# A change to a kernel

A Trainium2 kernel in raw Bass. Each change is traced through the code before it is run; then its result is given, and at the end why.

## The inputs

From the reference program:

~~~python
D_MODEL = 1024
BATCH = 1
SEQ = 1024
DEPTH = 2
GRID_W = 64
CTX_LEN = 256
D_MIX = 1024
HEAD_DIM = 64
EPS = 1e-6
A_GROUPS = 4
A_WIDTH = A_GROUPS * HEAD_DIM
CHUNK = 128
B_HEADS = 8
B_KV_HEADS = 2
B_GROUP = B_HEADS // B_KV_HEADS
B_WIDTH = B_HEADS * HEAD_DIM
B_KV_WIDTH = B_KV_HEADS * HEAD_DIM
Q_BLOCK = 128
ATTN_SCALE = HEAD_DIM ** -0.5
ROPE_THETA = 10000.0
HALF_ROT = HEAD_DIM // 2
ROPE_FREQS = HALF_ROT // 2
C_HEADS = 4
C_WIDTH = C_HEADS * HEAD_DIM
M_CHUNK = 128
F_BIAS_LO = 3.0
F_BIAS_HI = 6.0
SPLIT_SIZES = (A_WIDTH, A_WIDTH, A_WIDTH,
               B_WIDTH, B_KV_WIDTH, B_KV_WIDTH, B_WIDTH,
               C_WIDTH, C_WIDTH, C_WIDTH, C_WIDTH, C_WIDTH, 4 * C_HEADS)
D_IN = 3 * A_WIDTH + 2 * B_WIDTH + 2 * B_KV_WIDTH + 5 * C_WIDTH + 4 * C_HEADS
DEPTH_2 = 1
GLA_HEADS = 4
GLA_DK = 128
GLA_DV = 256
GLA_RANK = 16
GLA_TAU = 16.0
GLA_CHUNK = 64
GLA_QK = GLA_HEADS * GLA_DK
GLA_V = GLA_HEADS * GLA_DV
RET_HEADS = 4
RET_DK = 128
RET_DV = 256
def setup_inputs(seed=0):
    out = dict(first_inputs(seed))
    for name, value in second_inputs(seed + 1).items():
        if name != "x":
            out[name + "_2"] = value
    return out
def setup_inputs(seed=0):
    import zlib
    import numpy as np
    out = dict(_drawn_inputs(seed))
    spreads = {}
    factors = {'b_s': 8.0,
     'g_q': 8.0,
     'g_k': 8.0,
     'g_head': 5.52,
     'b_router_group_2': 3.547,
     'b_router_expert_2': 3.763}
    for name, (base, spread) in spreads.items():
        noise = np.random.default_rng([zlib.crc32(name.encode()), seed]).standard_normal(out[name].shape)
        drawn = base * np.exp(spread * noise) if base else spread * noise
        out[name] = __import__('jax').numpy.asarray(drawn.astype(out[name].dtype))
    for name, factor in factors.items():
        out[name] = (out[name] * factor).astype(out[name].dtype)
    return out
~~~

## The kernel

This version passes the check below. Parts that the changes do not touch are left out, as marked.

~~~python
from contextlib import ExitStack
import numpy as np
import concourse.bass as bass
from concourse import mybir
F32 = mybir.dt.float32
I32 = mybir.dt.int32
U32 = mybir.dt.uint32
ALU = mybir.AluOpType
ACT = mybir.ActivationFunctionType
AX = mybir.AxisListType.X
NC_T = 2
NL_T = 8
# ... lines 13 to 24 left out
        self.sem, self.step, self.n, self.at, self.counted = sem, step, 0, {}, False
    def by(self, *key):
        self.n += self.step
        assert self.at.setdefault(key, self.n) == self.n, key
        return self.sem, self.step
    def of(self, *key):
        return self.sem, (self.at[key] if self.counted else self.at.get(key, 1))
# ... lines 32 to 53 left out
def mid(ap, n):
    p, m = ap.shape
    return ap.unsqueeze(1).broadcast_to([p, n, m])
# ... lines 57 to 59 left out
        ins = e.matmul(out, l, r, start=(i == 0), stop=(i == n - 1))
    return ins
def turn(e, pairs, idn):
    for o, i in pairs:
        ins = e.transpose(o, i, idn)
    return ins
def tile(t):
    return slice(t * 128, (t + 1) * 128)
def half(g):
    return slice(g * 512, (g + 1) * 512)
# ... lines 70 to 87 left out
    before = None
# ... lines 89 to 92 left out
        before = u
    next(before, None)
    next(before, None)
def program(nc, I, out):
    with ExitStack() as ctx:
# ... lines 98 to 106 left out
        def signal(name, step=1):
# ... lines 108 to 116 left out
        P = [psum[:, i, :] for i in range(8)]
# ... lines 118 to 133 left out
        al = Arena(arena)
        ident, ones, sel4, bsel, small = al(128), al(128), al(4, 128), al(128), al(64)
# ... lines 136 to 166 left out
        proj, turned, prod = signal("pe_projected"), signal("pe_turned"), signal("pe_multiplied")
        acop, aexp, arst = signal("a_copied"), signal("a_exponentials"), signal("a_rstd")
        vsta, vcop, vmul = signal("v_statistics"), signal("v_copied"), signal("v_products")
        gmul = signal("g_products")
        const_in, stage_in = landed("constants_landed"), landed("stage_constants_landed")
# ... lines 172 to 187 left out
        def sp_setup(e):
            for dst, src in ((ident, I["k_ident"]),
# ... lines 190 to 193 left out
                e.dma_start(dst, src).then_inc(*const_in.by(const_in.n))
# ... lines 195 to 241 left out
        def v_ada_mod(e, n, g, bank):
            dst = (MODs[0], MODs[1], MOD2)[n]
# ... lines 244 to 246 left out
        al.at = top
# ... lines 248 to 333 left out
        al.at = keep
# ... lines 335 to 349 left out
        def pe_gm(e, l):
# ... lines 351 to 354 left out
            for p in range(NT // 2 + 1):
# ... lines 356 to 368 left out
                if p:
                    for t in gm_pair(l, p - 1):
                        x_ = vu[:, t % 4, :]
# ... lines 372 to 378 left out
        def a_gm(e, l):
            for p in range(NT // 2 + 1):
# ... lines 381 to 400 left out
                if p < NT // 2:
                    for t in (2 * p, 2 * p + 1):
                        e.wait_ge(*proj.of("gm1", l, t))
                        e.activation(KV[:, t, :], P[t % 2][:, 256:512], ACT.Copy).then_inc(*acop.by("kv", l, t))
                        if t in tiles_of(l):
# ... lines 406 to 411 left out
                            e.activation(vu[:, t % 4, :], P[2 + t % 2], ACT.Copy).then_inc(*acop.by("gmx", l, t))
        def v_gm_tile(e, l, t):
            x_ = vu[:, t % 4, :]
# ... lines 415 to 424 left out
            e.tensor_tensor(t1, t1, x_, ALU.mult).then_inc(*vmul.by("gmarg", l, t))
# ... lines 426 to 474 left out
        al.at = keep
# ... lines 476 to 487 left out
        def qk_parts(t, kind):
            n = 2 if kind == "k" else 8
            x_ = KV[:, t, 0:128] if kind == "k" else qs[:, t % 4, :]
            y_, z_, st = t1b[:, t % 2, 0:64 * n], t2b[:, t % 2, 0:64 * n], stb[:, t % 2, 0:n]
# ... lines 492 to 522 left out
        def a_qk(e, l):
            def norm(t, kind):
                n, x_, y_, z_, st = qk_parts(t, kind)
# ... lines 526 to 528 left out
            for p in range(NT // 2 + 1):
                ts, before = (2 * p, 2 * p + 1), (2 * p - 2, 2 * p - 1)
                if p < NT // 2:
                    for t in ts:
                        if t in tiles_of(l):
# ... lines 534 to 536 left out
                            e.activation(qs[:, t % 4, :], P[t % 2], ACT.Copy).then_inc(*acop.by("q", l, t))
                if p:
                    for t in before:
                        e.wait_ge(*turned.of("k", l, t))
                        e.activation(kT[:, :, tile(t)], P[2 + t % 2][:, 0:256].rearrange("p (g t) -> p g t", g=2),
                                     ACT.Copy).then_inc(*acop.by("kT", l, t))
# ... lines 543 to 559 left out
        def g_qk(e, l):
            def part(t, kind):
                n, x_, y_, z_, st = qk_parts(t, kind)
# ... lines 563 to 566 left out
                e.tensor_tensor(y_, x_, x_, ALU.mult).then_inc(*gmul.by("sq", l, t, kind))
# ... lines 568 to 584 left out
        def v_qk(e, l):
            e.wait_ge(*stage_in.of("qk", l))
            def part(t, kind):
                n, x_, y_, z_, st = qk_parts(t, kind)
# ... lines 589 to 664 left out
        al.at = mark
# ... lines 666 to 697 left out
        def pe_att(e, l):
# ... lines 699 to 703 left out
            def turn_P(u, g):
                take(g % 2)
                n = att_tiles(l, u) * 128
                turn(e, [(P[5 + g % 2][:, tile(2 * j + r)], Pm[:, u % 2, r * n + (2 * g + j) * 128:r * n + (2 * g + j + 1) * 128])
                         for j in range(2) for r in range(2)], ident).then_inc(*turned.by("P", l, u, g))
                bank_free[g % 2] = copied_P(l, u, g)
            def turn_values(u):
                e.wait_ge(*acop.of("values", l, u))
                take(1)
                turn(e, [(P[6][:, 0:128], Of[:, u % 2, :])], ident).then_inc(*turned.by("values", l, u))
                bank_free[1] = vmul.of("att", l, u)
            for u in range(len(units) + 2):
                if u < len(units):
# ... lines 717 to 720 left out
                    for r, a_, b_ in score_parts(l, u):
# ... lines 722 to 725 left out
                        if (r, b_) in ((0, T), (0, n - 256), (1, 256)) or n < T:
                            ins.then_inc(*prod.by("scores", l, u, r, b_))
# ... lines 728 to 760 left out
        def v_att(e, l):
            units = att_units(l)
            for u in range(len(units) + 2):
# ... lines 764 to 778 left out
                if 0 < u <= len(units):
                    for g in range(3, att_tiles(l, u - 1) // 2):
                        e.wait_ge(*turned.of("P", l, u - 1, g))
                        e.tensor_copy(PT[:, half(g)], P[5 + g % 2]).then_inc(*vcop.by("PT", l, u - 1, g))
# ... lines 783 to 797 left out
        def a_att(e, l):
            units = att_units(l)
            for u in range(len(units) + 1):
                if u:
                    for g in range(min(3, att_tiles(l, u - 1) // 2)):
                        e.wait_ge(*turned.of("P", l, u - 1, g))
                        e.activation(PT[:, half(g)], P[5 + g % 2], ACT.Copy).then_inc(*acop.by("PT", l, u - 1, g))
# ... lines 805 to 807 left out
                        e.wait_ge(*turned.of("P", l, u - 2, att_tiles(l, u - 2) // 2 - 1))
# ... lines 809 to 812 left out
                if u:
# ... lines 814 to 817 left out
                    e.activation(Of[:, v % 2, :], P[7][:, 0:128], ACT.Copy).then_inc(*acop.by("values", l, v))
        al.at = keep
# ... lines 820 to 825 left out
        al.at = top
# ... lines 827 to 868 left out
        def pe_ml_keys(e, l, t):
# ... lines 870 to 875 left out
            turn(e, [(P[4 + i][:, tile(j)], kc[:, t, tile(j)]) for j in range(2)], ident).then_inc(*turned.by("mlk", l, t))
        def a_ml(e, l):
            for t in range(NT + 1):
                if t < NT:
# ... lines 880 to 887 left out
                    e.activation(graw[:, i, :], P[2 + i][:, 0:256], ACT.Copy).then_inc(*acop.by("mlg", l, t))
# ... lines 889 to 893 left out
            for t in range(NT):
                e.wait_ge(*proj.of("ml4", l, t))
                e.activation(kc[:, t, :], P[t % 2][:, 0:256], ACT.Copy, scale=0.125).then_inc(*acop.by("mlk", l, t))
# ... lines 897 to 1099 left out
        def v_step(e, l, d, n):
            c, cs, full, full1 = step_of(l, d, n)
            p0, p1, pO = P[4 * d:4 * d + 3]
            pr, s_ = (p0, p1), scst[:, d, :]
# ... lines 1104 to 1136 left out
            if full:
# ... lines 1138 to 1143 left out
                if second(d, n) is None:
                    e.tensor_tensor(H3, n3[:, :, 0:64], bc(s_[:, 0:4], 64), ALU.mult).then_inc(*vmul.by("h", l, d, n))
# ... lines 1146 to 1152 left out
            if full and second(d, n) is not None:
                e.wait_ge(*gmul.of("sq", l, d, n))
                vo.seq(e, e.tensor_reduce(s_[:, 4:8], sqb[:, d, :].rearrange("p (h n) -> p h n", h=4), AX, ALU.add))
                e.tensor_scalar(s_[:, 4:8], s_[:, 4:8], 1.0 / 64, 1e-6, ALU.mult, ALU.add).then_inc(*vsta.by("hn", l, d, n))
        def a_step(e, l, d, n):
# ... lines 1158 to 1167 left out
            if full and second(d, n) is not None:
                s_ = scst[:, d, 4:8]
                e.wait_ge(*vsta.of("hn", l, d, n))
                ao.seq(e, e.activation(s_, s_, ACT.Ln))
                e.activation(s_, s_, ACT.Exp, scale=-0.5).then_inc(*arst.by("hn", l, d, n))
        def g_step(e, l, d, n):
# ... lines 1174 to 1181 left out
            if full and second(d, n) is not None:
                e.wait_ge(*vmul.of("h", l, d, n))
                if n and second(d, n - 1) is not None and full1:
                    e.wait_ge(*vsta.of("hn", l, d, n - 1))
                e.tensor_tensor(sqb[:, d, :], HF[:, c, :], HF[:, c, :], ALU.mult).then_inc(*gmul.by("sq", l, d, n))
            yield
            if full and second(d, n) is not None:
                H3 = HF[:, c, :].rearrange("p (h n) -> p h n", h=4)
                e.wait_ge(*arst.of("hn", l, d, n))
# ... lines 1191 to 1202 left out
        al.at = top
        yT = al(8, T)
        al.at = keep
# ... lines 1206 to 1259 left out
        def v_gate_diag(e, l, n):
            for q in range(2):
# ... lines 1262 to 1264 left out
                e.tensor_tensor(dg[:, q], mid(ident, 4), bc(cols, 128), ALU.mult).then_inc(*vsta.by("gate_row", l, n, q))
        def a_gate_rows(e, l, n):
            for q in range(2):
                e.wait_ge(*prod.of("gate_row", l, n, q))
                e.activation(gtr[:, gates_of(l)[n], half(q)], grow_bank(n, q), ACT.Copy).then_inc(*acop.by("gate_row", l, n, q))
# ... lines 1270 to 1282 left out
        def a_row(e, key, dst, n, banks):
            for j in range(n):
                e.wait_ge(*prod.of(*key, j))
                e.activation(dst[:, tile(j)], banks[j % len(banks)][:, 0:128], ACT.Copy).then_inc(*acop.by(*key, j))
# ... lines 1287 to 1341 left out
        def a_out(e, l):
# ... lines 1343 to 1348 left out
            def stats(key, t, src, s_):
# ... lines 1350 to 1352 left out
                e.activation(sqo, src, ACT.Square, accum_out=s_).then_inc(*arst.by(key + "s", l, t))
            def root(key, t, s_):
                e.wait_ge(*vsta.of(key, l, t))
                ao.seq(e, e.activation(s_, s_, ACT.Ln))
                e.activation(s_, s_, ACT.Exp, scale=-0.5).then_inc(*arst.by(key, l, t))
# ... lines 1358 to 1391 left out
        def v_out(e, l):
# ... lines 1393 to 1397 left out
            def mean(key, t, s_):
                e.wait_ge(*arst.of(key + "s", l, t))
                e.tensor_scalar(s_, s_, 1.0 / 1024, 1e-6, ALU.mult, ALU.add).then_inc(*vsta.by(key, l, t))
# ... lines 1401 to 1406 left out
            else:
                for u in range(NC_T):
                    s_ = sso[:, 1, u:u + 1]
                    mean("nin", u, s_)
                    e.wait_ge(*arst.of("nin", l, u))
                    e.tensor_scalar(Y[:, u, :], Y[:, u, :], s_, None, ALU.mult).then_inc(*vmul.by("norm", l + 1, u))
# ... lines 1413 to 1447 left out
        al.at = top
        xnT_2 = al(8, T)
        mask_at = al.at - 1024
        lmask, AF = al(8, 128), al(8)
        work = al.at
        OT, Yc = al(8, 1024), al(8, 1024)
# ... lines 1454 to 1457 left out
        al.at = work
        BF, BB, VT, KT, QT = [0, 0], [0, 0], [0, 0], [0, 0], [0, 0]
# ... lines 1460 to 1463 left out
        E, KF, KDF, KDB, WLR = al(T), al(2, 128), al(2, 128), al(2, 128), al(2, 128)
# ... lines 1465 to 1484 left out
        def due(g, slots, after=0):
            return [(h, i) for h in range(4) for i, s in enumerate(slots) if SLOTS * h + s + after == g]
        def due_next(g, slots, after=0):
# ... lines 1488 to 1501 left out
        def sp_gla_const(e):
# ... lines 1503 to 1508 left out
            e.dma_start(lmask, I["k_lmask"]).then_inc(*stage_in.by("lmask"))
            for t in tiles_of(1):
                e.wait_ge(*stored[t % 2].of(1, t))
        def sp_gla(e):
# ... lines 1513 to 1527 left out
            e.dma_start(OT[:, 0:6, :], OTD).then_inc(*ot_in.by("gla"))
# ... lines 1529 to 1539 left out
        def pe_lr_turn(e, t):
# ... lines 1541 to 1543 left out
            turn(e, [(P[3][0:32, 128:256], lrs[:, t % 2, :])], ident).then_inc(*turned.by("lr", t))
        def a_lr(e, t):
# ... lines 1546 to 1548 left out
            e.activation(lrs[:, t % 2, :], P[3][:, 0:32], ACT.Copy).then_inc(*acop.by("lr", t))
        def a_lr_turned(e, t):
            e.wait_ge(*turned.of("lr", t))
            e.activation(LRT[0:32, tile(t)], P[3][0:32, 128:256], ACT.Copy).then_inc(*acop.by("lrT", t))
        def pe_gla_z(e, h, i):
            d, n = divmod(i, 3)
            a_, b_ = COLS3[n]
# ... lines 1556 to 1561 left out
            e.matmul(P[6][:, 0:b_ - a_], WLR[0:32, d, :], LRT[0:32, a_:b_], start=True, stop=True).then_inc(*proj.by("z", h, i))
# ... lines 1563 to 1581 left out
        def v_gla_decay(e, h, i):
            d, n = divmod(i, 3)
            b_ = (BF, BB)[d][h % 2]
# ... lines 1585 to 1589 left out
            for c in range(5 * n - 5, 5 * n):
                v_, e_ = b_[:, tile(c)], E[:, tile(c)]
                if d:
                    v_, e_ = v_[:, ::-1], e_[:, ::-1]
# ... lines 1594 to 1600 left out
        def a_gla_end(e, h, i):
            b_, order = BB[h % 2], back_order()
# ... lines 1603 to 1636 left out
        def pe_gla_turn(e, h, f):
            t, b = back_order()[f], tile_bank(f)
            e.wait_ge(*acop.of("gla", h, f))
            turn(e, [(b[:, tile(1)], tmb[:, f % 2, 128:256])] +
                 ([(b[:, tile(0)], tmb[:, f % 2, 0:128])] if t >= NC_T else []), ident).then_inc(*turned.by("gla", h, f))
# ... lines 1642 to 1656 left out
        def pe_gla_kdb(e, h, n):
# ... lines 1658 to 1661 left out
            turn(e, [(P[5][:, 0:128], E[:, tile(c)])], ident).then_inc(*turned.by("kdb", h, n))
        def a_gla_kdb(e, h, n):
            e.wait_ge(*turned.of("kdb", h, n))
            e.activation(KDB[:, n % 2, :], P[5][:, 0:128], ACT.Copy).then_inc(*acop.by("kdb", h, n))
# ... lines 1666 to 1669 left out
        def v_gla_back(e, h, n):
            c, dst = back_order()[n], back_state(h, n + 1)
            e.wait_ge(*prod.of("back", h, n))
            if n == 0:
                e.tensor_copy(dst, P[5][:, 256:512]).then_inc(*vsta.by("back", h, n))
# ... lines 1675 to 1678 left out
        def a_gla_forth_end(e, h, c):
            b_ = BF[h % 2]
# ... lines 1681 to 1691 left out
        def pe_gla_kdf(e, h, c):
# ... lines 1693 to 1699 left out
            turn(e, [(P[4][:, 0:128], KF[:, c % 2, :])], ident).then_inc(*turned.by("kdf", h, c))
        def a_gla_kdf(e, h, c):
            e.wait_ge(*turned.of("kdf", h, c))
            e.activation(KDF[:, c % 2, :], P[4][:, 0:128], ACT.Copy).then_inc(*acop.by("kdf", h, c))
# ... lines 1704 to 1706 left out
        def v_gla_forth(e, h, c):
            dst = Sf[:, (c + 1) % 2, :]
            e.wait_ge(*prod.of("forth", h, c))
            if c == 0:
                e.tensor_copy(dst, P[4][:, 256:512]).then_inc(*vsta.by("forth", h, c))
# ... lines 1712 to 1780 left out
        def v_gla_scores(e, h, s):
            hf, n = s // 8, s % 8 - 1
            ac3 = gla_half(h, hf)[4]
            if n < 0:
                e.wait_ge(*prod.of("diagonal", h, hf))
                if not (h or hf):
                    e.wait_ge(*stage_in.of("lmask"))
# ... lines 1788 to 1818 left out
        def a_gla_gate(e, h, c):
            if c % 2 == 0:
# ... lines 1821 to 1823 left out
                e.activation(gz, P[6].rearrange("p (a b) -> p a b", a=2), ACT.Copy).then_inc(*acop.by("gg", h, (c - NC_T) // 2))
# ... lines 1825 to 1880 left out
        def pe_gla_out_turn(e, h, c):
# ... lines 1882 to 1885 left out
            turn(e, [(P[4][:, tile(j)], tm[:, c % 2, tile(j)]) for j in range(2)], ident).then_inc(*turned.by("gla_o", h, c))
        def a_gla_out(e, h, c):
            ts, i = tile(c - NC_T), c % 2
            e.wait_ge(*turned.of("gla_o", h, c))
            if h < 3:
                dst = ost[:, i, :].rearrange("p (j t) -> p j t", j=2)
                if h or c >= NC_T + 2:
                    e.wait_ge(*(ot_out[i].of(h, c - 2) if c >= NC_T + 2 else ot_out[i].of(h - 1, NT - 2 + i)))
            else:
                dst = OT[:, 6:8, ts]
                for j in range(2):
                    e.wait_ge(*ot_out[j].of(2, NT - 2 + j))
            e.activation(dst, P[4][:, 0:256].rearrange("p (j t) -> p j t", j=2), ACT.Copy).then_inc(*acop.by("gla_o", h, c))
# ... lines 1899 to 1996 left out
        al.at = ret_work
# ... lines 1998 to 2049 left out
        al.at = ret_work
# ... lines 2051 to 2131 left out
        def v_ret_in(e, h):
            order = back_order()
            vo.seq(e, e.memset(Sfr[:, 0, :], 0.0))
            for p in range(NT + 1):
# ... lines 2136 to 2139 left out
                if NC_T <= p < NT:
# ... lines 2141 to 2143 left out
                    e.tensor_tensor(ty.rearrange("p (a d) -> p a d", a=2), tmr[:, i, :].rearrange("p (a d) -> p a d", a=2),
                                    mid(rope2[:, i, 0:128], 2), ALU.mult).then_inc(*vsta.by("ret_rope", h, p))
# ... lines 2146 to 2222 left out
        def pe_ret_turn(e, h, c):
# ... lines 2224 to 2227 left out
            turn(e, [(P[6 + i][:, tile(j)], tmr[:, i, tile(j)]) for j in range(2)], ident).then_inc(*turned.by("ret_o", h, c))
# ... lines 2229 to 2257 left out
        def v_ret_out(e, h):
            e.wait_ge(*stage_in.of("ret", h))
            v_ret_scores(e, h, NC_T)
            for c in range(NC_T, NT):
                i = c % 2
                g_, o_, s1, s2 = ggr[:, i, :], tmr[:, i, :], rst2[:, 4 * i:4 * i + 1], rst2[:, 4 * i + 1:4 * i + 2]
# ... lines 2264 to 2266 left out
                v_logsig(e, g_, P[5][:, 0:256], g_).then_inc(*vsta.by("ret_gate", h, c))
                e.wait_ge(*aexp.of("ret_gates", h, c))
                e.tensor_tensor(g_, P[5][:, 0:256], g_, ALU.mult).then_inc(*vmul.by("ret_gate", h, c))
# ... lines 2270 to 2279 left out
                e.scalar_tensor_tensor(o_, o_, s2, g_, ALU.mult, ALU.mult).then_inc(*vmul.by("ret_o", h, c))
        def a_ret_turn(e, h, c):
            e.wait_ge(*turned.of("ret_o", h, c))
            e.activation(OT[:, 2 * h:2 * h + 2, tile(c - NC_T)], P[6 + c % 2][:, 0:256].rearrange("p (j t) -> p j t", j=2),
                         ACT.Copy).then_inc(*acop.by("ret_oT", h, c))
        def a_ret_out(e, h):
            for c in range(NC_T, NT):
# ... lines 2287 to 2296 left out
                e.activation(o_, P[2 + i][:, 0:256], ACT.Copy, accum_out=s1).then_inc(*acop.by("ret_o", h, c))
# ... lines 2298 to 2334 left out
        al.at = ret_work
        gtr2, xr2, sq2, ss2 = al(1024), al(2, 1024), al(1024), al(NL_T)
        dgs["gate_row2"] = al(2, 128)
        XO = xnT_2.rearrange("p k t -> p (k t)")[:, 0:8192].rearrange("p (t n) -> p t n", t=8)
        gtr3 = xnT_2.rearrange("p k t -> p (k t)")[:, 8192:9216]
        def sp_out2(e):
            load_w(e, ("out2", 0), I["w_out2"][0], 512, proj.of("merge_m", "br", 0, 7))
# ... lines 2342 to 2355 stand in the diff
            e.wait_ge(*acop.of("gate_row2", 7))
            for t in range(NL_T):
                for h in range(2):
                    if t >= 4:
                        e.wait_ge(*(vcop if h else acop).of("y2", t - 4))
                    turn(e, [(P[2 * (t % 4) + h][:, tile(j)], Yc[:, t, tile(4 * h + j)]) for j in range(4)], ident
# ... lines 2362 to 2368 stand in the diff
                            e.wait_ge(*vmul.of("out2g", t - 2, g))
                        else:
# ... lines 2371 to 2383 stand in the diff
            for t in range(NL_T):
                e.wait_ge(*turned.of("y2", t, 0))
                for j in range(4):
                    ins = e.activation(OT[:, j, tile(t)], P[2 * (t % 4)][:, tile(j)], ACT.Copy)
                ins.then_inc(*acop.by("y2", t))
            for t in range(NL_T + 1):
                if t:
# ... lines 2391 to 2397 stand in the diff
                    s_ = ss2[:, t:t + 1]
                    e.wait_ge(*vmul.of("out2x", t, 1))
                    if t:
                        e.wait_ge(*arst.of("out2s", t - 1))
                    e.activation(sq2, XO[:, t, :], ACT.Square, accum_out=s_).then_inc(*arst.by("out2s", t))
                    e.wait_ge(*vsta.of("out2", t))
                    ao.seq(e, e.activation(s_, s_, ACT.Ln))
                    e.activation(s_, s_, ACT.Exp, scale=-0.5).then_inc(*arst.by("out2", t))
        def v_out2(e):
            v_row(e, ("gate_row2",), MOD2[:, 16:24, 0], 8)
# ... lines 2408 to 2412 left out
            e.wait_ge(*acop.of("gate_row2", 7))
            for t in range(NL_T + 1):
                if t < NL_T:
                    for g in range(2):
                        e.wait_ge(*proj.of("out2", t, g))
                        e.tensor_tensor(XO[:, t, half(g)], P[2 * (t % 2) + g], gtr2[:, half(g)], ALU.mult
                                        ).then_inc(*vmul.by("out2g", t, g))
                        e.wait_ge(*rows_in[t % 2].of("res2", t))
                        e.wait_ge(*vmul.of("out2g", t, g))
                        e.tensor_tensor(XO[:, t, half(g)], XO[:, t, half(g)], xr2[:, t % 2, half(g)], ALU.add
                                        ).then_inc(*vmul.by("out2x", t, g))
                if t:
# ... lines 2425 to 2431 stand in the diff
                    s_ = ss2[:, t:t + 1]
                    e.wait_ge(*arst.of("out2s", t))
                    e.tensor_scalar(s_, s_, 1.0 / 1024, 1e-6, ALU.mult, ALU.add).then_inc(*vsta.by("out2", t))
# ... lines 2435 to 2448 stand in the diff
        sl = sel4.rearrange("p a b -> p (a b)")
        s8, ints = sl[:, 0:96].rearrange("p (a b) -> p a b", a=12), sl[:, 96:264].bitcast(I32)
        sidx, gidx, widx, base = ints[:, 0:32], ints[:, 32:64], ints[:, 64:96], ints[:, 96:168]
        w12, eps = s8[:, 9:11, :], sl[:, 272:273]
# ... lines 2453 to 2455 left out
        def sp_route(e):
            e.dma_start(br, I["b_router"].partition_broadcast(128)).then_inc(*stage_in.by("b_router"))
            e.dma_start(rev, I["k_rev"]).then_inc(*stage_in.by("k_rev"))
            e.dma_start(tri, I["k_tri"]).then_inc(*stage_in.by("k_tri"))
            e.dma_start(iota, I["k_iota"]).then_inc(*stage_in.by("k_iota"))
# ... lines 2461 to 2476 stand in the diff
            e.matmul(b[:, 0:256], ones, PS[:, 0:8, :].rearrange("p t x -> p (t x)"), start=False, stop=True)
            ins = e.matmul(b[:, 256:288], ones, PS[:, 8, :], start=True, stop=True)
            ins.then_inc(*prod.by("ranks"))
            e.wait_ge(*vsta.of("gate_row3"))
            for j in range(8):
                ins = e.matmul(P[6 + j // 4][:, tile(j % 4)], ones, dg3[:, j, :], start=True, stop=True)
            ins.then_inc(*prod.by("gate_row3"))
            e.wait_ge(*vmul.of("slots"))
            for n in range(16):
# ... lines 2486 to 2494 stand in the diff
            e.activation(s8[:, 8, :], s8[:, 8, :], ACT.Exp).then_inc(*aexp.by("second"))
            e.wait_ge(*prod.of("gate_row3"))
# ... lines 2497 to 2503 stand in the diff
                    for a in range(m):
                        ins = e.memset(dst[:, i, :].rearrange("p (a b) -> p a b", b=m)[:, :, a], float(at[i][a]))
            ins.then_inc(*gmul.by("places"))
# ... lines 2507 to 2509 left out
            go.seq(e, e.tensor_tensor(dl, dl, rb, ALU.subtract))
            e.wait_ge(*stage_in.of("route"))
            for j in range(2):
                e.tensor_scalar(tk[:, j, :], tokid, 1.0 + 1024 * j, None, ALU.add)
            e.tensor_scalar(thr, iota[:, 0:16], 64.0, 64.0, ALU.mult, ALU.add).then_inc(*gmul.by("tables"))
        def v_weights(e):
            def step(ins):
                vo.seq(e, ins)
            e.wait_ge(*aexp.of("gx"))
# ... lines 2519 to 2525 left out
        def v_route(e):
            def step(ins):
                vo.seq(e, ins)
            def pick_first(oh, val, vmax, n, r_, t_):
                step(e.tensor_tensor(oh, val, bc(vmax, n), ALU.is_equal))
                step(e.tensor_tensor(oh, oh, mid(r_, 8), ALU.mult))
                step(e.tensor_reduce(t_, oh, AX, ALU.max))
# ... lines 2533 to 2545 stand in the diff
            e.tensor_tensor(gx, gl, bc(s8[:, 0, :], 4), ALU.subtract).then_inc(*vsta.by("gx"))
            step(e.tensor_scalar(go_, go_, -1.0, 1e30, ALU.add, ALU.mult))
            em4 = em.rearrange("p t (g x) -> p (t g) x", g=4)
            el4 = em2.rearrange("p t (g x) -> p (t g) x", g=4)
            step(e.tensor_copy(em2, el))
            step(e.tensor_tensor(em4, el4, bc(go_.rearrange("p t g -> p (t g)"), 8), ALU.add))
            step(e.tensor_reduce(s8[:, 4, :], em, AX, ALU.max))
            pick_first(oh1, em, s8[:, 4, :], 32, rev[:, 4:36], s8[:, 5, :])
            step(e.scalar_tensor_tensor(em2, oh1, -3e30, em, ALU.mult, ALU.add))
            step(e.tensor_reduce(s8[:, 6, :], em2, AX, ALU.max))
            pick_first(oh2, em2, s8[:, 6, :], 32, rev[:, 4:36], s8[:, 7, :])
            step(e.tensor_tensor(MS, oh1, oh2, ALU.add))
            step(e.memset(PS[:, 0, :], 0.0))
            for t in range(8):
                ins = e.tensor_tensor(PS[:, t + 1, :], PS[:, t, :], MS[:, t, :], ALU.add)
                if t < 7:
                    step(ins)
            ins.then_inc(*vsta.by("chosen"))
            e.tensor_tensor(s8[:, 8, :], s8[:, 6, :], s8[:, 4, :], ALU.subtract).then_inc(*vsta.by("second"))
            for j in range(8):
# ... lines 2566 to 2571 stand in the diff
            step(e.tensor_copy(C, P[4][:, 256:288]))
            step(e.tensor_tensor(cx, bc(C, 14), mid(thr[:, 1:15], 32), ALU.is_gt))
            step(e.tensor_reduce(nx, cx, AX, ALU.add))
            step(e.tensor_scalar(fr, C, 64.0, None, ALU.is_le))
# ... lines 2576 to 2589 stand in the diff
            step(e.tensor_tensor(tmp, mid(Fi, 16), bc(q_, 32), ALU.is_le))
            step(e.tensor_reduce(s_, tmp, AX, ALU.add))
            step(e.tensor_scalar(g_, b_, 2.0, None, ALU.is_ge))
            step(e.tensor_tensor(d_, s_, e_, ALU.subtract))
            step(e.tensor_tensor(d_, d_, g_, ALU.mult))
            step(e.tensor_tensor(s_, e_, d_, ALU.add))
            step(e.scalar_tensor_tensor(row, b_, -64.0, r_, ALU.mult, ALU.add))
            step(e.tensor_scalar(z_, b_, 0.0, 64.0, ALU.is_equal, ALU.mult))
            step(e.tensor_tensor(row, row, z_, ALU.add))
            step(e.tensor_tensor(SL, mid(iota, 16), bc(row, 128), ALU.is_equal))
            step(e.tensor_tensor(BL, mid(iota[:, 0:32], 16), bc(s_, 32), ALU.is_equal))
            e.tensor_tensor(BL, BL, bc(tk.rearrange("p j t -> p (j t)"), 32), ALU.mult).then_inc(*vmul.by("slots"))
            step(e.tensor_scalar(rq, Fi, -1.0, None, ALU.add))
            step(e.tensor_tensor(cmp, mid(Xi, 32), bc(rq, 32), ALU.is_le))
            step(e.tensor_reduce(xe, cmp, AX, ALU.add))
            step(e.tensor_scalar(vx, xe, 31.5, None, ALU.is_lt))
            step(e.tensor_tensor(vx, vx, fr, ALU.mult))
# ... lines 2607 to 2613 stand in the diff
            v_weights(e)
            e.wait_ge(*prod.of("slots"))
            step(e.tensor_scalar(gs[:, 2, :], P[5][:, 0:NB], 0.0, 4096.0, ALU.is_equal, ALU.mult))
            step(e.scalar_tensor_tensor(gs[:, 0, :], P[5][:, 0:NB], -1.0, gs[:, 2, :], ALU.add, ALU.add))
            step(e.tensor_scalar(gs[:, 1, :], gs[:, 0, :], 1024.0, -1024.0, ALU.is_ge, ALU.mult))
            step(e.tensor_tensor(gs[:, 1, :], gs[:, 1, :], gs[:, 0, :], ALU.add))
            step(e.tensor_copy(ints[:, 0:64].rearrange("p (a b) -> p a b", a=2), gs[:, 0:2, :]))
        xb = [Yc[:, 2 + i, :].rearrange("p (k t) -> p k t", k=8) for i in range(2)]
        yo = [Yc[:, 4 + i, :] for i in range(2)]
        hd = [Yc[:, 0, 256 * i:256 * i + 256] for i in range(2)]
        hT = [Yc[:, 0, 512 + 256 * i:768 + 256 * i].rearrange("p (f t) -> p f t", f=2) for i in range(2)]
# ... lines 2625 to 2631 stand in the diff
                if n >= 4:
                    e.wait_ge(*prod.of("down", n - 4, 1))
                e.dma_start(arena[:, at_dn[n % 4]:at_dn[n % 4] + 2048], I["w_dn"][tile(n), :]).then_inc(*dn_in[n % 4].by(n))
        def rows_of(table, n):
# ... lines 2636 to 2641 left out
        def g_further_up(e, n):
            if n >= 2:
                e.wait_ge(*proj.of("up", n - 2))
            e.indirect_dma_start(guO[:, n % 2, :], None, I["w_gu"], rows_of(widx, n), bounds_check=4095, oob_is_err=False
                                 ).then_inc(*xgu_in[n % 2].by(n))
        def g_further_down(e, n):
            if n >= 2:
# ... lines 2649 to 2661 stand in the diff
                    g_gather(e, n + 2)
                if n:
                    m = n - 1
                    e.wait_ge(*vcop.of("down", m, 1))
                    e.indirect_dma_start(YB, rows_of(sidx, m), yo[m % 2], None, bounds_check=2047, oob_is_err=False
                                         ).then_inc(*yb_out[m % 2].by(m))
                if n + 2 < NB:
                    g_further_up(e, n + 2)
                if n + 1 < NB:
                    g_further_down(e, n + 1)
# ... lines 2672 to 2678 left out
        def pe_up(e, n):
            gu, x_, b = weight(("gu", n), 512), xb[n % 2], P[2 + n % 2]
# ... lines 2681 to 2691 left out
        def pe_hidden(e, n):
# ... lines 2693 to 2696 left out
            turn(e, [(b[:, tile(f)], hd[i][:, tile(f)]) for f in range(2)], ident).then_inc(*turned.by("hidden", n))
# ... lines 2698 to 2780 left out
        def sp_final(e):
# ... lines 2782 to 2784 left out
            for t in range(NL_T):
                e.dma_start(Yc[:, t, :], YB[tile(t), :]).then_inc(*y1_in[t].by(t))
                e.dma_start(OT[:, t, :], YB[tile(NL_T + t), :]).then_inc(*y2_in[t].by(t))
                if t == 0:
                    e.dma_start(nfr, I["norm_final"].partition_broadcast(128)).then_inc(*stage_in.by("nfr"))
            for t in range(NL_T):
                e.wait_ge(*vmul.of("final", t))
                e.dma_start(out[tile(t), :], Yc[:, t, :]).then_inc(*fin_out.by(t))
            e.wait_ge(*fin_out.of(NL_T - 1))
        def a_final(e):
            for i in range(NL_T + 2):
                if i < NL_T:
                    e.wait_ge(*y1_in[i].of(i))
                    e.activation(Yc[:, i, :], Yc[:, i, :], ACT.Copy, scale=w12[:, 0, i:i + 1]).then_inc(*acop.by("first", i))
# ... lines 2799 to 2922 left out
        def gpsimd(e):
# ... lines 2924 to 2941 left out
            g_merge(e, "bg")
            meet(e, "g", ("merged", "bg"))
            g_ret(e)
            meet(e, "g", ("ret",))
# ... lines 2946 to 2951 stand in the diff
        def sync(e):
            sp_setup(e)
            sp_rows_in(e)
# ... lines 2955 to 2981 left out
def second_inputs(r, x):
# ... lines 2983 to 2990 left out
    gq, gk, gv, gg, lf, lb, rq, rk, rv, rg, mg, mr = part
# ... lines 2992 to 3018 left out
def _constants():
# ... lines 3020 to 3037 left out
    row, col = (tok // 64).astype(np.float32), (tok % 64).astype(np.float32)
# ... lines 3039 to 3138 left out
~~~

## The check

Each version is built for the chip and then run in the instruction-level simulator with its race detector on. The run must end, and the outputs must be finite and agree with the reference within bounds. A version can fail by a data race, a semaphore race, a deadlock, NaN or inf, wrong values, a read of memory that it has not written, or a refusal by the build. The simulator fills memory that was never written with NaN and refuses most reads of bytes that still belong to an earlier tile.

## Change 1, to the kernel above

~~~diff
--- before.py
+++ after.py
@@ -2342,14 +2342,17 @@
             load_w(e, ("out2", 1), I["w_out2"][1], 512, proj.of("merge_b", "br", 1, 7))
             all_met(e, ("merged", "br"))
             for t in range(NL_T):
+                if t == 2:
+                    e.wait_ge(*acop.of("gate_row2", 7))
+                    sp_route(e)
                 if t >= 2:
                     e.wait_ge(*vmul.of("out2x", t - 2, 1))
                 e.dma_start(xr2[:, t % 2, :], X2[tile(t), :]).then_inc(*rows_in[t % 2].by("res2", t))
-            e.wait_ge(*acop.of("gate_row2", 7))
-            sp_route(e)
             for t in range(NL_T):
                 e.wait_ge(*vmul.of("hn", t))
                 e.dma_start(HN[tile(t), :], Yc[:, t, :]).then_inc(*hn_out[t].by(t))
+        def logit(t):
+            return P[6 + t // 4][:, 64 * (t % 4):64 * (t % 4) + 36]
         def pe_out2(e):
             w = [weight(("out2", g), 512) for g in range(2)]
             pe_row(e, ("gate_row2",), 8, P[0:4])
@@ -2362,7 +2365,7 @@
                          ).then_inc(*turned.by("y2", t, h))
             e.wait_ge(*acop.of("y2", 7))
             e.wait_ge(*vcop.of("y2", 7))
-            for t in range(NL_T + 1):
+            for t in range(NL_T + 2):
                 if t < NL_T:
                     for g in range(2):
                         if t >= 2:
@@ -2371,13 +2374,22 @@
                             e.wait_ge(*w_ready(("out2", g)))
                         mm(e, P[2 * (t % 2) + g], [(OT[:, k, tile(t)], w[g][:, k, :]) for k in range(8)]
                            ).then_inc(*proj.by("out2", t, g))
-                if t:
+                if t >= 2:
+                    u = t - 2
+                    if u == 0:
+                        e.wait_ge(*stage_in.of("route"))
+                    e.wait_ge(*acop.of("hn", u))
+                    e.wait_ge(*vcop.of("hn", u))
+                    for k in range(8):
+                        ins = e.matmul(logit(u), OT[:, k, tile(u)], wr[:, k, :], start=(k == 0), stop=(k == 7))
+                    ins.then_inc(*proj.by("logits", u))
+                if 1 <= t <= NL_T:
                     u = t - 1
                     e.wait_ge(*vmul.of("hn", u))
                     for h in range(2):
-                        if u >= 2:
-                            e.wait_ge(*(vcop if h else acop).of("hn", u - 2))
-                        turn(e, [(P[4 + 2 * (u % 2) + h][:, tile(j)], Yc[:, u, tile(4 * h + j)]) for j in range(4)], ident
+                        if u:
+                            e.wait_ge(*(vcop if h else acop).of("hn", u - 1))
+                        turn(e, [(P[4 + h][:, tile(j)], Yc[:, u, tile(4 * h + j)]) for j in range(4)], ident
                              ).then_inc(*turned.by("hn", u, h))
         def a_out2(e):
             a_row(e, ("gate_row2",), gtr2, 8, P[0:4])
@@ -2391,7 +2403,7 @@
                     u = t - 1
                     e.wait_ge(*turned.of("hn", u, 0))
                     for j in range(4):
-                        ins = e.activation(OT[:, j, tile(u)], P[4 + 2 * (u % 2)][:, tile(j)], ACT.Identity,
+                        ins = e.activation(OT[:, j, tile(u)], P[4][:, tile(j)], ACT.Identity,
                                            bias=MOD2[:, 24 + j, 0:1], scale=AF[:, j:j + 1])
                     ins.then_inc(*acop.by("hn", u))
                 if t < NL_T:
@@ -2425,7 +2437,7 @@
                     u = t - 1
                     e.wait_ge(*turned.of("hn", u, 1))
                     for j in range(4):
-                        ins = e.tensor_scalar(OT[:, 4 + j, tile(u)], P[5 + 2 * (u % 2)][:, tile(j)],
+                        ins = e.tensor_scalar(OT[:, 4 + j, tile(u)], P[5][:, tile(j)],
                                               AF[:, 4 + j:5 + j], MOD2[:, 28 + j, 0:1], ALU.mult, ALU.add)
                     ins.then_inc(*vcop.by("hn", u))
                 if t < NL_T:
@@ -2435,14 +2447,15 @@
                     e.wait_ge(*arst.of("out2", t))
                     e.tensor_scalar(Yc[:, t, :], XO[:, t, :], s_, None, ALU.mult).then_inc(*vmul.by("hn", t))
         al.at = ret_work
-        em, em2, OH, go_, gx, LG, PS = al(8, 32), al(8, 32), al(2, 8, 32), al(8, 4), al(8, 4), al(8, 36), al(9, 32)
-        MS, R, C, nx, fr, Xi, Fi, xst, rq, xe, vx, wf, zero = al(8, 32), al(8, 32), *[al(32) for _ in range(11)]
-        pj, bs, gs, tmp, cb, cx = al(10, 16), al(2, 36), al(3, 32), al(16, 32), al(16, 15), al(32, 14)
+        em, em2, OH, go_, LG, PS = al(8, 32), al(8, 32), al(2, 8, 32), al(8, 4), al(8, 36), al(9, 32)
+        MS, R, C, nx, fr, Xi, Fi, xst, rq, xe, wf, zero = al(8, 32), al(8, 32), *[al(32) for _ in range(10)]
+        pj, tmp, cb, cx = al(10, 16), al(16, 32), al(16, 15), al(32, 14)
         cmp = arena[:, ret_work:ret_work + 1024].rearrange("p (a b) -> p a b", a=32)
         assert al.at <= ret_work + 4096
         al.at = ret_work + 4104
         wr, br, rev, tri, iota, tokid, tk, thr = al(8, 36), al(36), al(36), al(128), al(128), al(8), al(2, 8), al(16)
-        rb, dl, lgT, BL, SL, dg3 = al(2, 36), al(2, 36), al(512), al(16, 32), al(16, 128), lmask
+        rb, dl, BL, SL, dg3 = al(2, 36), al(2, 36), al(16, 32), al(16, 128), lmask
+        gx, vx, bs, gs = al(8, 4), al(32), al(2, 36), al(3, 32)
         assert al.at <= ret_work + 8192
         al.at = ret_work
         guO, XG = al(2, 4096), al(3, 1024)
@@ -2461,16 +2474,6 @@
             e.dma_start(tokid, I["k_tokid"]).then_inc(*stage_in.by("k_tokid"))
             e.dma_start(wr, I["w_router"]).then_inc(*stage_in.by("route"))
         def pe_route(e):
-            e.wait_ge(*stage_in.of("route"))
-            e.wait_ge(*acop.of("hn", NL_T - 1))
-            e.wait_ge(*vcop.of("hn", NL_T - 1))
-            for k in range(8):
-                for g in range(2):
-                    ins = e.matmul(P[0][64 * g:64 * g + 36, :], wr[:, k, :], OT[:, k, half(g)], start=(k == 0), stop=(k == 7))
-            ins.then_inc(*proj.by("logits"))
-            e.wait_ge(*acop.of("logits"))
-            e.wait_ge(*vcop.of("logits"))
-            turn(e, [(P[1][:, tile(j)], lgT[:, tile(j)]) for j in range(4)], ident).then_inc(*turned.by("logits"))
             b = P[4]
             e.wait_ge(*vsta.of("chosen"))
             e.matmul(b[:, 0:256], tri, MS.rearrange("p t x -> p (t x)"), start=True, stop=False)
@@ -2486,9 +2489,6 @@
                 ins = e.matmul(P[5][:, 0:NB], SL[:, n, :], BL[:, n, :], start=(n == 0), stop=(n == 15))
             ins.then_inc(*prod.by("slots"))
         def a_route(e):
-            e.wait_ge(*proj.of("logits"))
-            e.wait_ge(*gmul.of("lgT"))
-            e.activation(lgT[0:36, :], P[0][0:36, :], ACT.Copy).then_inc(*acop.by("logits"))
             e.wait_ge(*vsta.of("gx"))
             e.activation(gx, gx, ACT.Exp).then_inc(*aexp.by("gx"))
             e.wait_ge(*vsta.of("second"))
@@ -2497,7 +2497,6 @@
             for g in range(2):
                 e.activation(gtr3[:, half(g)], P[6 + g], ACT.Copy)
         def g_route(e):
-            e.memset(lgT, 0.0).then_inc(*gmul.by("lgT"))
             for at, dst in (((at_gu[first_gu:] + at_gu[:first_gu], at_dn), rb), ((at_xgu, at_xdn), dl)):
                 for i in range(2):
                     m = len(at[i])
@@ -2533,13 +2532,10 @@
                 step(e.tensor_tensor(oh, oh, bc(t_, n), ALU.is_equal))
             oh1, oh2 = OH[:, 0], OH[:, 1]
             e.wait_ge(*stage_in.of("route"))
-            e.wait_ge(*gmul.of("lgT"))
-            e.wait_ge(*proj.of("logits"))
-            e.tensor_copy(lgT[64:100, :], P[0][64:100, :]).then_inc(*vcop.by("logits"))
+            e.wait_ge(*proj.of("logits", NL_T - 1))
             gl, el = LG[:, :, 0:4], LG[:, :, 4:36]
-            e.wait_ge(*turned.of("logits"))
             for g in range(2):
-                step(e.tensor_tensor(LG[:, 4 * g:4 * g + 4, :], P[1].rearrange("p (t x) -> p t x", t=4)[:, :, 64 * g:64 * g + 36],
+                step(e.tensor_tensor(LG[:, 4 * g:4 * g + 4, :], P[6 + g][:, 0:256].rearrange("p (t x) -> p t x", t=4)[:, :, 0:36],
                                      mid(br, 4), ALU.add))
             step(e.tensor_reduce(s8[:, 0, :], gl, AX, ALU.max))
             pick_first(go_, gl, s8[:, 0, :], 4, rev[:, 0:4], s8[:, 1, :])
@@ -2566,6 +2562,10 @@
                 ins = e.tensor_scalar(dg3[:, j, :], ident, MOD2[:, 40 + j, 0:1], None, ALU.mult)
             ins.then_inc(*vsta.by("gate_row3"))
             step(e.memset(zero, 0.0))
+            r_, e_, x_, b_, q_, s_, g_, d_, row, z_ = [pj[:, n, :] for n in range(10)]
+            OHf = OH.rearrange("p j t x -> p (j t) x")
+            step(e.tensor_tensor(tmp, OHf, mid(iota[:, 0:32], 16), ALU.mult))
+            step(e.tensor_reduce(e_, tmp, AX, ALU.add))
             e.wait_ge(*gmul.of("tables"))
             e.wait_ge(*prod.of("ranks"))
             step(e.tensor_copy(R, P[4][:, 0:256].rearrange("p (t x) -> p t x", t=8)))
@@ -2576,14 +2576,11 @@
             step(e.tensor_tensor_scan(Xi, nx, zero, 0.0, ALU.add, ALU.add))
             step(e.tensor_tensor_scan(Fi, fr, zero, 0.0, ALU.add, ALU.add))
             step(e.tensor_tensor(xst, Xi, nx, ALU.subtract))
-            r_, e_, x_, b_, q_, s_, g_, d_, row, z_ = [pj[:, n, :] for n in range(10)]
-            OHf = OH.rearrange("p j t x -> p (j t) x")
             tmp2, OH2 = tmp.rearrange("p (j t) x -> p j (t x)", j=2), OH.rearrange("p j t x -> p j (t x)")
             step(e.tensor_tensor(tmp2, OH2, mid(R.rearrange("p t x -> p (t x)"), 2), ALU.mult))
             step(e.tensor_reduce(r_, tmp, AX, ALU.add))
-            for dst, by in ((e_, iota[:, 0:32]), (x_, xst)):
-                step(e.tensor_tensor(tmp, OHf, mid(by, 16), ALU.mult))
-                step(e.tensor_reduce(dst, tmp, AX, ALU.add))
+            step(e.tensor_tensor(tmp, OHf, mid(xst, 16), ALU.mult))
+            step(e.tensor_reduce(x_, tmp, AX, ALU.add))
             step(e.tensor_tensor(cb, bc(r_, 15), mid(thr[:, 0:15], 16), ALU.is_ge))
             step(e.tensor_reduce(b_, cb, AX, ALU.add))
             step(e.scalar_tensor_tensor(q_, b_, -2.0, x_, ALU.add, ALU.add))
@@ -2607,7 +2604,7 @@
             step(e.tensor_scalar(wf, vx, -8192.0, 8192.0, ALU.mult, ALU.add))
             step(e.scalar_tensor_tensor(wf, xe, 128.0, wf, ALU.mult, ALU.add))
             step(e.tensor_scalar(wf, wf, tokid[:, 0:1], None, ALU.add))
-            step(e.tensor_copy(widx, wf))
+            e.tensor_copy(widx, wf).then_inc(*vsta.by("further"))
             step(e.tensor_tensor(bs[:, :, 0:32], mid(vx, 2), dl[:, :, 0:32], ALU.mult))
             step(e.tensor_tensor(bs[:, :, 0:32], bs[:, :, 0:32], rb[:, :, 0:32], ALU.add))
             step(e.tensor_copy(base.rearrange("p (a b) -> p a b", a=2)[:, :, 0:32], bs[:, :, 0:32]))
@@ -2625,7 +2622,7 @@
         sg = [Yc[:, 1, 256 * i:256 * i + 256] for i in range(2)]
         def sp_experts(e):
             freed = [proj.of("merge_m", "br", 1, 7), proj.of("out2", 7, 0), proj.of("out2", 7, 1)]
-            e.wait_ge(*proj.of("logits"))
+            e.wait_ge(*proj.of("logits", NL_T - 1))
             for n in range(NB):
                 load_w(e, ("gu", n), I["w_gu"][tile(n), :].rearrange("p (k n) -> p k n", k=8), 512,
                        freed[n] if n < 3 else proj.of("up", n - 3))
@@ -2649,13 +2646,15 @@
                 e.wait_ge(*prod.of("down", n - 2, 1))
             e.indirect_dma_start(arena[:, at_xdn[n % 2]:at_xdn[n % 2] + 2048], None, I["w_dn"], rows_of(widx, n),
                                  bounds_check=4095, oob_is_err=False).then_inc(*xdn_in[n % 2].by(n))
-        def g_experts(e):
+        def g_first(e):
             for t in range(NL_T):
                 e.wait_ge(*hn_out[t].of(t))
+            e.wait_ge(*vsta.of("further"))
+            g_further_up(e, 0)
+            g_further_down(e, 0)
+        def g_experts(e):
             g_gather(e, 0)
             g_gather(e, 1)
-            g_further_up(e, 0)
-            g_further_down(e, 0)
             g_further_up(e, 1)
             for n in range(NB + 1):
                 if n + 2 < NB:
@@ -2946,6 +2945,7 @@
             g_merge(e, "br")
             meet(e, "g", ("merged", "br"))
             g_route(e)
+            g_first(e)
             meet(e, "g", ("routed",))
             g_experts(e)
             meet(e, "g", ("experts",))
~~~

### Trace

1. Hunks, in order.
 - `sp_out2`: `sp_route` moves to `t == 2`, behind the same `acop gate_row2 7` wait. It touches `stage_in` and the constants from `ret_work+4104`. `logit(t)` names 36 columns of P[6] or P[7].
 - `pe_out2`: ten trips. Per-tile logits go to P[6]/P[7] with `proj ("logits", u)`. Turns use P[4]/P[5] only, waiting on u-1.
 - `a_out2`, `v_out2`: they read P[4] and P[5].
 - Allocation: `lgT` goes; `gx, vx, bs, gs` move above 4104.
 - `pe_route`, `a_route`, `g_route`, `v_route`: the old logits path with `lgT` goes. Logits are read from P[6+g].
 - `v_route`: `e_` is computed early, and `widx` increments `vsta ("further")` instead of taking a step.
 - `sp_experts` waits for `("logits", 7)`. `g_first` issues further gathers 0 before `meet "routed"`.

2. Do the early constants overwrite live out2 buffers? Offsets from `ret_work`: gtr2 0..1024, xr2 ..3072, sq2 ..4096, ss2 ..4104, `dgs["gate_row2"]` 4104..4360. The DMA targets are wr 4104..4392, br and rev ..4464, tri and iota ..4720, tokid ..4728. Only the diagonals overlap. ACT copying gate row 7 implies that PE read the last diagonal, and `e.wait_ge(*acop.of("gate_row2", 7))` stands before `sp_route`. Earlier tenants are behind `all_met(e, ("merged", "br"))`. `rb`, which gpsimd writes early, stays at 4760, beyond dgs.

3. `stage_in` is shared by six DMAs in flight. Every printed wait on this batch is for "route", the last key, whose count needs all six in full. The next printed user is "nfr" in `sp_final`. No wait here can be met by a partial mixture.

4. PE, first trips. t=0: out2 0 into P0/P1. t=1: out2 1 into P2/P3, then turn 0 into P4/P5 after `vmul hn 0`. t=2: out2 2 waits `out2g 0`; logits 0 waits for route and for acop/vcop hn 0; then turn 1 waits for hn 0 copies. ACT copies hn 0 in its trip 1, after turn 0, which PE issued one trip earlier. SP issues route before its first `out2x` wait, so the route wait has no cycle.

5. Middle trip t=5: out2 5, logits 3, turn 4. Turn 4 needs acop/vcop hn 3, already required by logits 3. Turn 4's input `vmul hn 4` comes from vector trip 4, which needs out2 4, issued at PE trip 4. At t=8 there are logits 6 and turn 7; at t=9 the guard `1 <= t <= NL_T` bars a turn and logits 7 run. All eight are counted, so no wait lacks its increment.

6. Could single buffering collide in PSUM? Turn u writes P4 after ACT's hn u-1, and P5 after vector's hn u-1. Out2 holds banks 0 to 3. P6/P7 were last used by y2 tiles 3 and 7; `acop y2 7` and `vcop y2 7` precede the loop. Nobody reads P6/P7 until vector's wait for `("logits", 7)`. PSUM ownership closes there.

7. Does each `start=(k == 0)` destroy earlier logits in the bank? The Trainium skill's PSUM page says that the first matmul of a group clears written bits across the 2 KiB bank but not the data. Groups run one after another: logits 0 ends at k=7 before logits 1 starts at column 64. No open group loses bits. Tile 3 ends at column 228, inside the 256 viewed, and the view takes only columns 0:36 of each 64, all written.

8. Values: OT[:, k, tile(u)] is K=128 by 128 tokens and `wr[:, k, :]` is 128 by 36, so out is tokens by 36. Tiles 0..3 are in P6 and 4..7 in P7, matching `LG[:, 4 * g:4 * g + 4, :]`. The vector operation has one PSUM input; br is in SBUF. OT tile u is fully written by hn u (j 0..3 by ACT, 4..7 by vector), both waited for.

9. Removed `lgT`: its memset, both copies, the turn and the waits on `gmul lgT`, `acop logits`, `vcop logits`, `turned logits` are all gone together. P4 for ranks is written after `vsta chosen`, hence after all logits and all hn copies. Gate row 3 overwrites P6/P7 after `vsta gate_row3`, issued after the stepped LG reads.

10. Space: the first block is 1632 through PS, 2144 through R, 2464 through ten vectors, then pj 160, tmp 512, cb 240, cx 448: 3824 of 4096. The ten names match `range(10)`. The second block: 656 + 144 + 512 + 2048 + 32 + 32 + 72 + 96 = 3592, ending at 7696 of 8192. `cmp` covers em, em2, OH (0..1024), as its shape needs; OH's last use, for x_, precedes it.

11. Early `e_`: iota is covered by the route wait, OH by steps, and tmp/pj are vector's own; its tmp overlap with sq2 is behind ACT's final out2 squares. The next tmp write is ordered by `step`. PE meanwhile reads only MS, PS, tri, ones and dg3.

12. `g_further_up(e, 0)` writes guO slot 0, offsets 0..4096, before "routed". What still uses them? After widx the printed vector lines use vx, dl, rb, bs, base, gs, ints and P5: vx, bs, gs, gx lie at 7464 and above. PE's slot matmuls read SL and BL, above 4104. PE's MS/PS reads ended with `prod ranks`, which vector waited for before R. LG's unstepped reader for gx increments `vsta`, counted before "further". Part of `v_weights` is left out.

13. Is widx complete for gpsimd? wf is stepped before the copy, and the copy itself carries `vsta further`; `e.wait_ge(*vsta.of("further"))` is met only on completion. Dropping its step is harmless to the bs product, which does not read widx.

14. Is the target of `g_further_down(e, 0)`, `at_xdn[0]`, free? Its address is left out. All HN stores are waited for, and "further" implies that OT, Yc turns and out2 are finished. Among what could still be live are dg3 (lmask), gtr3, XO, P5 inputs and the upper routing block; no printed line puts slot 0 there.

15. Can the early wait hang? g_route issues "tables" before g_first, vector needs only that and PE ranks to reach "further", and SP's HN stores need only `vmul hn`. None waits for gpsimd's "routed" arrival. `sp_experts` waits for the last logits, so OT is no freer than before.

16. The riskiest new access is the gather into guO slot 0 over routing scratch; the `vsta further` wait together with the moved gx, vx, bs and gs closes it on the printed lines. The unseen `at_xdn[0]` and `v_weights` keep some doubt of a race. The expected outcome is a pass.

Verdict before the run: it passes the check (chance of passing: 79 in 100).

### Result

The version passed the check. It also gave the right result on a Trainium2 chip.

## Why change 1 passed

A near version deadlocked:

~~~text
DeadlockException: Deadlock detected!
simulate(): machine quiescent with 19 timeline(s) still parked — deadlock:
  core 0 I-12469: parked on SemWait { wait: SyncWait { sync_type: semaphore, id: 121, ant_name: Some("stage_constants_landed"), wait_mode: sem_ge_imm, wait_value: Some(688), wait_reg: None }, receive_overhead_ns: 12 }
  core 0 I-24590: parked on SemWait { wait: SyncWait { sync_type: semaphore, id: 111, ant_name: Some("pe_turned"), wait_mode: sem_ge_imm, wait_value: Some(872), wait_reg: None }, receive_overhead_ns: 7 }
[cut]
~~~

From that version to this one:

~~~diff
--- before.py
+++ after.py
@@ -2343,9 +2343,10 @@
             all_met(e, ("merged", "br"))
             for t in range(NL_T):
+                if t == 2:
+                    e.wait_ge(*acop.of("gate_row2", 7))
+                    sp_route(e)
                 if t >= 2:
                     e.wait_ge(*vmul.of("out2x", t - 2, 1))
                 e.dma_start(xr2[:, t % 2, :], X2[tile(t), :]).then_inc(*rows_in[t % 2].by("res2", t))
-            e.wait_ge(*acop.of("gate_row2", 7))
-            sp_route(e)
             for t in range(NL_T):
                 e.wait_ge(*vmul.of("hn", t))
~~~

The fragile place is the route wait that per-tile logits put inside `pe_out2`'s loop. At trip 2 PE issues out2 tile 2, then stops at `e.wait_ge(*stage_in.of("route"))` before logits 0, turn 1 and out2 tile 3.

In the near version `sp_route(e)` followed the whole row loop, whose trips wait for `vmul.of("out2x", t - 2, 1)`, up to tile 5. Tile 3's sum, which SP needs at its trip 5, needs out2 tile 3, which PE issues only after the route wait. SP therefore never issued the constants. The park on `stage_constants_landed` at 688 fits PE at that wait; gpsimd's own `e.wait_ge(*stage_in.of("route"))` in `g_route` waits for the same count and would park too. The park on `pe_turned` at 872 is likely ACT or Vector waiting for turn 1 of "hn". The message names no engines.

The line that keeps this version right is `if t == 2:` with `sp_route(e)`, ahead of SP's first out2x wait. Its only guard there, `acop.of("gate_row2", 7)`, depends on work before PE's tile loop. It also protects the early writes over the row's diagonals, since ACT's last copy follows PE's last read of them. The deciding rule is that each engine has its own instruction stream and takes it in order, so a wait holds back everything behind it.

The trace in hindsight. The forecast was right. Step 4 decided it: "SP issues route before its first `out2x` wait, so the route wait has no cycle" is exactly the difference from the near version. Step 2 closed the overwrite risk of the early loads. Offsets 4360, 4392, 4760, 3824, 7464 and 7696 recount correctly. Steps 12 and 14 left `v_weights` and `at_xdn[0]` open because those lines are left out; the clean race-detector run settles both for the checker. The chip result was also right, though one right result does not prove every order there.

To carry over. When a consumer of loaded constants moves inside a pipelined loop, check that the loading engine issues the loads before any of its own waits that depend on trips behind the consumer's new wait, and that the earlier load still waits for the last reader of the bytes it overwrites.
